# A change to a kernel

A Trainium2 kernel in Tile for eight cores. Each change is traced through the code before it is run; then its result is given, and at the end why.

## The inputs

From the reference program:

~~~python
D_MODEL = 1024
BATCH = 1
SEQ = 512
DEPTH = 1
GRID_W = 64
CTX_LEN = 256
RET_W = D_MODEL // 2
RET_HEADS = 4
RET_HEAD_DIM = RET_W // RET_HEADS
RET_CHUNK = 128
ROPE_BASE = 10000.0
ROPE_FREQS = RET_HEAD_DIM // 4
FNET_W = D_MODEL // 4
FNET_GROUPS = 4
FNET_GROUP_DIM = FNET_W // FNET_GROUPS
GMLP_W = D_MODEL // 4
GMLP_GROUPS = 4
GMLP_GROUP_DIM = GMLP_W // GMLP_GROUPS
GMLP_CHUNK = 128
N_BRANCH = 3
D_FF = 4 * D_MODEL
EPS = 1e-6
IN_W = 4 * RET_W + FNET_W + 2 * GMLP_W + N_BRANCH * D_MODEL
IN_SPLITS = (RET_W, 2 * RET_W, 3 * RET_W, 4 * RET_W, 4 * RET_W + FNET_W,
             4 * RET_W + FNET_W + GMLP_W, 4 * RET_W + FNET_W + 2 * GMLP_W)
kernel_name = "hybrid_retention_fourier_sgu_prefix_dit"
_first_inputs = setup_float32
_narrow_inputs = setup_float32
~~~

## The kernel

This version passes the check below.

~~~python
import numpy as np
import ml_dtypes
from concourse import mybir
import concourse.bass as bass
from concourse.masks import make_identity
BF = mybir.dt.bfloat16
F32 = mybir.dt.float32
ACT = mybir.ActivationFunctionType
ALU = mybir.AluOpType
AX = mybir.AxisListType
C8 = ("core_a", "core_b", "hbm")
GROUPS = [list(range(8))]
EPS = 1e-6
def input_shard_spec():
    ab = ("core_a", "core_b")
    return {
        "c": (None, C8),
        "c_ctx": (C8,),
        "w_mod": (None, C8, None),
        "ret_decay_logit": (None, None, ab),
        "sgu_w_s": (None, ab, None, None),
        "sgu_b_s": (None, ab, None),
        "sgu_norm": (None, ab),
        "w_branch_a": (None, None, C8),
        "w_branch_b": (None, None, C8),
        "w_branch_c": (None, None, C8),
        "w_out": (None, C8, None),
        "w_up": (None, None, C8),
        "w_down": (None, C8, None),
    }
def _tables():
    freqs = 10000.0 ** (-np.arange(32) / 32.0)
    shared = np.zeros((128, 400))
    fa = np.outer(freqs, np.arange(8))
    fb = np.outer(freqs, np.arange(64))
    for q in range(2):
        shared[64 * q:64 * q + 32, 0:8] = np.cos(fa)
        shared[64 * q:64 * q + 32, 8:16] = np.sin(fa)
        shared[64 * q + 32:64 * q + 64, 16:80] = np.cos(fb)
        shared[64 * q + 32:64 * q + 64, 80:144] = np.sin(fb)
    i = np.arange(64)
    shared[i + 64, 144 + i] = -1.0
    shared[i, 144 + i + 64] = 1.0
    jk = np.outer(i, i) * (2 * np.pi / 64)
    shared[0:64, 272:336] = np.cos(jk) / 8.0
    shared[0:64, 336:400] = -np.sin(jk) / 8.0
    per = np.zeros((2, 128, 778))
    p = np.arange(128)
    for half in range(2):
        for res in range(4):
            k = half * 256 + 4 * np.arange(64) + res
            th = (np.outer(p, k) % 512) * (2 * np.pi / 512)
            c, sn = np.cos(th) / np.sqrt(512.0), np.sin(th) / np.sqrt(512.0)
            per[half, :, res * 128:res * 128 + 128] = np.concatenate([c, sn], axis=1)
            if res == 1:
                per[half, :, 512:640] = np.concatenate([-sn, c], axis=1)
            if res == 3:
                per[half, :, 640:768] = np.concatenate([sn, -c], axis=1)
        per[half, :, 768:772] = shared[:, 4 * half:4 * half + 4]
        per[half, :, 772:776] = shared[:, 8 + 4 * half:12 + 4 * half]
        per[half, :, 776] = half * 256
    return shared.astype(ml_dtypes.bfloat16), per.astype(ml_dtypes.bfloat16)
def kernel(tc, ins, outs):
    nc = tc.nc
    V, S, P, T, Y = nc.vector, nc.scalar, nc.gpsimd, nc.tensor, nc.sync
    shared_np, per_np = _tables()
    shared_d = nc.inline_tensor(shared_np, name="shared_tab")
    per_d = nc.inline_tensor(per_np, name="percore_tab")
    from contextlib import ExitStack
    with ExitStack() as es:
        pool = es.enter_context(tc.sbuf_pool(name="sb", bufs=1))
        psp = es.enter_context(tc.psum_pool(name="ps", bufs=8))
        es.enter_context(tc.manual_schedule())
        def sb(shape, dt, name, tag=None):
            return pool.tile(shape, dt, name=name, tag=tag or name)
        cnt = [0]
        def bank(shape=(128, 512), dt=F32):
            cnt[0] += 1
            return psp.tile(list(shape), dt, name=f"bk{cnt[0]}", tag="bk")
        def after(later, earlier, reason="pace"):
            tc.add_manual_dep(later.ins, earlier.ins.name,
                              mybir.DependencyInfo(mybir.DependencyClass.Sync, mybir.DependencyReason.DATA), reason=reason)
        R1 = sb([128, 8, 32], F32, "R1")
        R2 = sb([128, 8, 32], F32, "R2")
        G = sb([128, 8, 512], BF, "G")
        RY = [[sb([128, 8, 128], BF, f"RY{a}{i}") for i in range(2)] for a in range(2)]
        H = [[sb([128, 8, 128], BF, f"H{a}{i}") for i in range(2)] for a in range(2)]
        RV = [[sb([128, 8, 128], BF, f"RV{a}{i}") for i in range(2)] for a in range(2)]
        OG = [sb([128, 8, 256], BF, f"OG{i}") for i in range(2)]
        cc = es.enter_context(tc.collective(
            replica_groups=GROUPS, sems=17,
            shared_outs=[R1[:], R2[:], G[:]] + [t[:] for z in (RY, H, RV) for w in z for t in w] + [o[:] for o in OG]))
        sems = list(cc.sems)
        def gather(dst, src):
            s = sems.pop(0)
            inc = cc.remote_dma_broadcast_einops(dst, src, remote_sem=s, repeat="R p f -> S p R f")
            cc.wait_inc(s, inc, acquire=[dst])
        def a2a(dst, src):
            s = sems.pop(0)
            inc = cc.remote_dma_broadcast_einops(dst, src, remote_sem=s, rearrange="R p S f -> S p R f")
            cc.wait_inc(s, inc, acquire=[dst])
        cT = sb([128, 2], BF, "cT")
        xs = sb([128, 4, 1024], BF, "xs", "xs_h")
        cs = sb([128, 2, 1024], BF, "cs", "cs_h")
        wm = sb([128, 6144], BF, "wm", "wm_dd")
        wk = sb([128, 8, 128], BF, "wk")
        wv = sb([128, 8, 128], BF, "wv")
        wq = sb([128, 8, 128], BF, "wq")
        wg = sb([128, 8, 128], BF, "wg")
        wfuv = sb([128, 8, 3, 64], BF, "wfuv")
        wgt = [sb([128, 8, 128], BF, f"wgt{i}") for i in range(3)]
        per = sb([128, 778], BF, "per")
        sh = sb([128, 400], BF, "sh")
        xo = sb([64, 1024], BF, "xo")
        wa = sb([128, 4, 128], BF, "wa")
        wbc = sb([128, 4, 128], BF, "wbc")
        wo = sb([128, 1024], BF, "wo")
        wup = sb([128, 8, 512], BF, "wup")
        wdn = sb([128, 4, 1024], BF, "wdn")
        xv = ins["x"][0].rearrange("(t p) d -> p t d", p=128)
        win = ins["w_in"][0].rearrange("(k p) n -> p k n", p=128)
        Y.dma_start(out=cT[:, 0:1], in_=ins["c"][0, :].rearrange("(p o) -> p o", o=1))
        S.dma_start(out=cT[:, 1:2], in_=ins["c_ctx"][:].rearrange("(p o) -> p o", o=1))
        wmd = S.dma_start(out=wm[:, 0:2048], in_=ins["w_mod"][0, :, 0:2048])
        S.preload_act_table_set("natural_log_exp_and_others")
        Y.dma_start(out=xs[:, 0, :], in_=xv[:, 0, :])
        for t in range(1, 4):
            Y.dma_start(out=xs[:, t, :], in_=xv[:, t, :])
        pid = Y.partition_id()
        hh = pid // 2
        half_ = pid % 2
        q_ = [wmd]
        def load(out, in_, win_=3, dep=None):
            d = Y.dma_start(out=out, in_=in_)
            if dep is not None:
                after(d, dep)
            elif len(q_) >= win_:
                after(d, q_[-win_])
            q_.append(d)
            return d
        base_b = sb([128, 1], BF, "base_b")
        Y.dma_start(out=base_b[:], in_=per_d[bass.ds(half_, 1), :, 776:777].rearrange("o p f -> p (o f)"))
        load(wk[:], win[:, :, bass.ds(hh * 128 + 512, 128)], dep=wmd)
        load(wv[:], win[:, :, bass.ds(hh * 128 + 1024, 128)])
        load(sh[:], shared_d[:])
        load(per[:], per_d[bass.ds(half_, 1)].rearrange("o p f -> p (o f)"))
        load(cs[:], ins["ctx"][0].rearrange("(t p) d -> p t d", p=128))
        load(wq[:], win[:, :, bass.ds(hh * 128, 128)])
        for b_ in range(3):
            load(wfuv[:, :, b_, :], win[:, :, bass.ds(hh * 64 + 2048 + 256 * b_, 64)])
        load(wg[:], win[:, :, bass.ds(hh * 128 + 1536, 128)])
        for i in range(3):
            load(wgt[i][:], win[:, :, bass.ds(pid * 128 + 2816 + 1024 * i, 128)])
        for a in range(2):
            load(xo[32 * a:32 * a + 32], ins["x"][0, bass.ds(pid * 32 + 256 * a, 32), :])
        load(wa[:], ins["w_branch_a"][0].rearrange("(k p) n -> p k n", p=128))
        load(wbc[0:64], ins["w_branch_b"][0].rearrange("(k p) n -> p k n", p=64))
        load(wbc[64:128], ins["w_branch_c"][0].rearrange("(k p) n -> p k n", p=64))
        load(wo[:], ins["w_out"][0])
        ident = sb([128, 128], BF, "ident")
        make_identity(nc, ident[:])
        vrow1 = sb([24, 128], BF, "vrow1")
        vrow2 = sb([56, 128], BF, "vrow2")
        bm = ins["b_mod"][0].rearrange("(j p) -> j p", p=128)
        P.dma_start(out=vrow1[0:16, :], in_=bm[0:16, :])
        P.dma_start(out=vrow1[16:24, :], in_=ins["g_pre_mix"][0].rearrange("(j p) -> j p", p=128))
        lgt = sb([128, 2], BF, "lgt")
        P.dma_start(out=lgt[:], in_=ins["ret_decay_logit"][0].rearrange("a b -> b a").broadcast_to([128, 2]))
        iot = sb([128, 640], F32, "iot", "iot_a")
        P.iota(iot[:], pattern=[[1, 640]], base=-384, channel_multiplier=-1, allow_small_or_imprecise_dtypes=True)
        wu = sb([128, 512], BF, "wu")
        V.memset(wu[:], 0.0)
        epst = sb([128, 1], F32, "epst")
        V.memset(epst[:], EPS)
        one_d = sb([128, 128], BF, "one_d")
        V.memset(one_d[:], 1.0 / 1024.0)
        one_h = sb([128, 128], BF, "one_h")
        V.memset(one_h[:], 1.0 / 128.0)
        ones = sb([128, 64], BF, "ones")
        V.memset(ones[:], 1.0)
        def rsq(out, in_, bias=None):
            if bias is None:
                S.activation(out=out, in_=in_, func=ACT.Ln)
            else:
                S.activation(out=out, in_=in_, func=ACT.Ln, bias=bias)
            S.activation(out=out, in_=out, func=ACT.Exp, scale=-0.5)
        WB = bank()
        def warm(n, w=512):
            for _ in range(n):
                T.matmul(WB[:, 0:w], lhsT=wu[:, 0:128], rhs=wu[:, 0:w], start=True, stop=True)
        vpid = V.partition_id()
        vhalf = vpid % 2
        ce = sb([128, 2], F32, "ce")
        cb = sb([128, 2], BF, "cb")
        s1 = sb([128, 32], F32, "s1")
        sA = sb([128, 6], F32, "sA")
        sB = sb([128, 6], F32, "sB")
        rr = sb([128, 6], F32, "rr")
        junk = sb([128, 512], BF, "junk")
        junk2 = sb([128, 512], BF, "junk2")
        xb = [None] * 4
        def src(t):
            return xs[:, t, :] if t < 4 else cs[:, t - 4, :]
        def squares(t):
            S.activation(out=junk[:], in_=src(t)[:, 0:512], func=ACT.Square, scale=1.0 / 32.0, accum_out=sA[:, t:t + 1])
            V.scalar_tensor_tensor(out=junk2[:], in0=src(t)[:, 512:1024], scalar=1.0 / 1024.0, in1=src(t)[:, 512:1024],
                                   op0=ALU.mult, op1=ALU.mult, accum_out=sB[:, t:t + 1])
        def rnorm(t):
            c = slice(t, t + 1)
            V.scalar_tensor_tensor(out=sA[:, c], in0=sA[:, c], scalar=EPS, in1=sB[:, c], op0=ALU.add, op1=ALU.add)
            S.activation(out=rr[:, c], in_=sA[:, c], func=ACT.Ln)
            S.activation(out=rr[:, c], in_=rr[:, c], func=ACT.Exp, scale=-0.5)
        def scale_t(t):
            for a in range(2):
                V.tensor_scalar(out=src(t)[:, a * 512:a * 512 + 512], in0=src(t)[:, a * 512:a * 512 + 512], scalar1=rr[:, t:t + 1],
                                scalar2=None, op0=ALU.mult)
        def trans(t):
            for k in range(8):
                T.transpose(xb[k // 2][:, k % 2, t * 128:t * 128 + 128], src(t)[:, k * 128:k * 128 + 128], ident[:])
        warm(8)
        S.activation(out=ce[:], in_=cT[:], func=ACT.Exp, scale=-1.0)
        V.tensor_scalar(out=ce[:], in0=ce[:], scalar1=1.0, scalar2=None, op0=ALU.add)
        V.reciprocal(out=ce[:], in_=ce[:])
        V.tensor_tensor(out=cb[:], in0=cT[:], in1=ce[:], op=ALU.mult)
        squares(0)
        pm = bank([128, 16, 2])
        for j in range(16):
            T.matmul(pm[:, j, :], lhsT=wm[:, j * 128:j * 128 + 128], rhs=cb[:], start=True, stop=True)
        rnorm(0)
        scale_t(0)
        S.copy(out=s1[:], in_=pm[:].rearrange("p a b -> p (a b)"))
        gather(R1[:], s1[:])
        for i in range(4):
            xb[i] = bank([128, 2, 512], BF)
        trans(0)
        squares(1)
        rnorm(1)
        lx = sb([128, 2], F32, "lx")
        la = sb([128, 2], F32, "la")
        lg = sb([128, 2], F32, "lg")
        squares(2)
        scale_t(1)
        squares(3)
        rnorm(2)
        rnorm(3)
        warm(2)
        trans(1)
        scale_t(2)
        V.tensor_scalar(out=lx[:], in0=lgt[:], scalar1=-1.0, scalar2=None, op0=ALU.mult)
        V.tensor_tensor(out=la[:], in0=lx[:], in1=lgt[:], op=ALU.min)
        scale_t(3)
        vp = bank([128, 80], BF)
        T.transpose(vp[:, 0:24], vrow1[:], ident[0:24, 0:24])
        vT = sb([128, 80], F32, "vT")
        S.copy(out=vT[:, 0:24], in_=vp[:, 0:24])
        S.activation(out=la[:], in_=la[:], func=ACT.Exp)
        S.activation(out=la[:], in_=la[:], func=ACT.Ln, bias=1.0)
        warm(1)
        trans(2)
        m1 = sb([128, 32], F32, "m1")
        V.tensor_reduce(out=m1[:], in_=R1[:].rearrange("p r f -> p f r"), axis=AX.X, op=ALU.add)
        m1v = m1[:].rearrange("p (a b) -> p a b", b=2)
        V.tensor_tensor(out=m1v, in0=m1v, in1=vT[:, 0:16].unsqueeze(2).broadcast_to([128, 16, 2]), op=ALU.add)
        V.scalar_tensor_tensor(out=m1v[:, 8:16, :], in0=m1v[:, 8:16, :], scalar=1.0,
                               in1=vT[:, 16:24].unsqueeze(2).broadcast_to([128, 8, 2]), op0=ALU.add, op1=ALU.mult)
        warm(1)
        trans(3)
        warm(2)
        hT = sb([128, 8, 512], BF, "hT")
        hcT = sb([128, 8, 256], BF, "hcT")
        hq = sb([128, 8, 256], BF, "hq")
        nlg = sb([128, 1], F32, "nlg")
        basef = sb([128, 1], F32, "basef")
        bf_ = sb([128, 1], F32, "bf_")
        bb_ = sb([128, 1], F32, "bb_")
        P.tensor_copy(out=basef[:], in_=base_b[:])
        P.tensor_scalar(out=lg[:], in0=lgt[:], scalar1=0.0, scalar2=None, op0=ALU.min)
        P.tensor_tensor(out=lg[:], in0=lg[:], in1=la[:], op=ALU.subtract)
        P.tensor_scalar(out=nlg[:], in0=lg[:, 1:2], scalar1=-1.0, scalar2=None, op0=ALU.mult)
        P.tensor_scalar(out=bf_[:], in0=basef[:], scalar1=256.0, scalar2=lg[:, 0:1], op0=ALU.add, op1=ALU.mult)
        P.tensor_scalar(out=bb_[:], in0=basef[:], scalar1=-512.0, scalar2=nlg[:], op0=ALU.add, op1=ALU.mult)
        def modul(dst, srcp, k, b, eng):
            if eng:
                V.tensor_scalar(out=dst, in0=srcp, scalar1=m1v[:, 8 + k, b:b + 1], scalar2=m1v[:, k, b:b + 1], op0=ALU.mult, op1=ALU.add)
            else:
                S.activation(out=dst, in_=srcp, func=ACT.Identity, scale=m1v[:, 8 + k, b:b + 1], bias=m1v[:, k, b:b + 1])
        KO = (0, 2, 1, 3, 6, 7, 4, 5)
        for k, e in ((2, 1), (0, 0), (3, 1), (1, 0), (6, 1), (4, 0), (7, 1), (5, 1)):
            modul(hT[:, k, :], xb[k // 2][:, k % 2, :], k, 0, e)
        KT = bank()
        VB = bank([128, 4, 128])
        for k in KO:
            T.matmul(KT[:], lhsT=wk[:, k, :], rhs=hT[:, k, :], start=(k == 0), stop=(k == 5))
        for k in range(8):
            for t in range(4):
                T.matmul(VB[:, t, :], lhsT=hT[:, k, t * 128:t * 128 + 128], rhs=wv[:, k, :],
                         start=(k == 0 and t == 0), stop=(k == 7), skip_group_check=True)
        cosT = sb([128, 8, 64], BF, "cosT")
        sinT = sb([128, 8, 64], BF, "sinT")
        def rope_tab(o, a, b0):
            P.tensor_tensor(out=o[:], in0=a.unsqueeze(2).broadcast_to([128, 8, 64]),
                            in1=sh[:, b0:b0 + 64].unsqueeze(1).broadcast_to([128, 8, 64]), op=ALU.add)
        rope_tab(cosT, sh[:, 0:8], 16)
        rope_tab(sinT, sh[:, 8:16], 80)
        ws = sb([128, 128], BF, "ws")
        P.dma_start(out=ws[:], in_=ins["sgu_w_s"][0, 0])
        gnr = sb([128, 64], BF, "gnr")
        P.dma_start(out=gnr[:], in_=ins["sgu_norm"][:].broadcast_to([128, 64]))
        bsc = sb([128, 1], BF, "bsc")
        P.dma_start(out=bsc[:], in_=ins["sgu_b_s"][0, 0].rearrange("(p o) -> p o", o=1))
        M = sb([128, 640], BF, "M")
        MC = sb([128, 384], BF, "MC")
        Dp = sb([128, 640], F32, "Dp", "z0")
        Dn = sb([128, 640], F32, "Dn", "z1")
        F1 = sb([128, 640], BF, "F1")
        F2 = sb([128, 640], BF, "F2")
        E1 = sb([128, 384], BF, "E1")
        E2 = sb([128, 384], BF, "E2")
        DK = 128.0 ** -0.5
        V.tensor_copy(out=hq[:], in_=hT[:, :, bass.ds(vhalf * 256, 256)])
        V.tensor_scalar(out=Dp[:], in0=iot[:], scalar1=basef[:], scalar2=0.0, op0=ALU.add, op1=ALU.max)
        V.tensor_scalar(out=Dn[:], in0=iot[:], scalar1=basef[:], scalar2=0.0, op0=ALU.add, op1=ALU.min)
        S.activation(out=E1[:], in_=iot[:, 256:640], func=ACT.Exp, scale=lg[:, 0:1], bias=bf_[:])
        S.activation(out=E2[:], in_=iot[:, 256:640], func=ACT.Exp, scale=nlg[:], bias=bb_[:])
        ks = sb([128, 512], BF, "ks")
        S.activation(out=ks[:], in_=KT[:], func=ACT.Copy, scale=DK)
        kr = sb([128, 512], BF, "kr")
        kt = sb([128, 512], BF, "kt")
        cosf = cosT[:].rearrange("p a b -> p (a b)")
        sinf = sinT[:].rearrange("p a b -> p (a b)")
        P.tensor_tensor(out=kr[:], in0=ks[:], in1=cosf, op=ALU.mult)
        rot = sh[:, 144:272]
        RK = bank()
        T.matmul(RK[:], lhsT=rot, rhs=ks[:], start=True, stop=True)
        squares(4)
        squares(5)
        S.activation(out=F1[:], in_=Dp[:], func=ACT.Exp, scale=lg[:, 0:1])
        V.scalar_tensor_tensor(out=sA[:, 4:6], in0=sA[:, 4:6], scalar=EPS, in1=sB[:, 4:6], op0=ALU.add, op1=ALU.add)
        rsq(rr[:, 4:6], sA[:, 4:6])
        S.activation(out=F2[:], in_=Dn[:], func=ACT.Exp, scale=nlg[:])
        scale_t(4)
        scale_t(5)
        V.tensor_tensor(out=kt[:], in0=RK[:], in1=sinf, op=ALU.mult)
        P.tensor_tensor(out=MC[:], in0=E1[:], in1=E2[:], op=ALU.add)
        P.tensor_tensor(out=kr[:], in0=kr[:], in1=kt[:], op=ALU.add)
        P.tensor_tensor(out=M[:], in0=F1[:], in1=F2[:], op=ALU.mult)
        bm2 = bm[16:48, :]
        P.dma_start(out=vrow2[0:32, :], in_=bm2)
        for j, nm in enumerate(["g_post_mix", "g_pre_mlp", "g_post_mlp"]):
            P.dma_start(out=vrow2[32 + 8 * j:40 + 8 * j, :], in_=ins[nm][0].rearrange("(j p) -> j p", p=128))
        QB = bank([128, 256])
        for k in range(8):
            T.matmul(QB[:], lhsT=wq[:, k, :], rhs=hq[:, k, :], start=(k == 0), stop=(k == 7))
        cbk = [bank([128, 4, 256], BF) for _ in range(2)]
        KC = (0, 4, 1, 5, 2, 6, 3, 7)
        for t in range(2):
            for k in KC:
                T.transpose(cbk[k // 4][:, k % 4, t * 128:t * 128 + 128], src(4 + t)[:, k * 128:k * 128 + 128], ident[:])
        qs = sb([128, 256], BF, "qs")
        S.copy(out=qs[:], in_=QB[:])
        vv = sb([128, 6, 128], BF, "vv")
        S.copy(out=vv[:, 0:4, :], in_=VB[:])
        for k in range(4):
            modul(hcT[:, k, :], cbk[0][:, k, :], k, 1, 0)
            modul(hcT[:, 4 + k, :], cbk[1][:, k, :], 4 + k, 1, 1)
        RQ = bank([128, 256])
        T.matmul(RQ[:], lhsT=rot, rhs=qs[:], start=True, stop=True)
        UB = bank([128, 256])
        for c in range(2):
            for k in range(8):
                T.matmul(UB[:, 128 * c:128 + 128 * c], lhsT=hq[:, k, c * 128:c * 128 + 128],
                         rhs=wfuv[:, k, 1:3, :].rearrange("p b n -> p (b n)"), start=(k == 0), stop=(k == 7))
        qr = sb([128, 256], BF, "qr")
        qt = sb([128, 256], BF, "qt")
        uvg = sb([128, 256], F32, "uvg")
        ux = sb([128, 256], F32, "ux")
        GC = 2.0 * 0.7978845608028654
        V.tensor_scalar(out=ux[:], in0=UB[:], scalar1=-8.0, scalar2=None, op0=ALU.max)
        V.scalar_tensor_tensor(out=uvg[:], in0=ux[:], scalar=GC * 0.044715, in1=ux[:], op0=ALU.mult, op1=ALU.mult)
        V.scalar_tensor_tensor(out=uvg[:], in0=uvg[:], scalar=GC, in1=ux[:], op0=ALU.add, op1=ALU.mult)
        S.activation(out=uvg[:], in_=uvg[:], func=ACT.Exp, scale=-1.0)
        S.activation(out=uvg[:], in_=uvg[:], func=ACT.Ln, bias=1.0)
        S.activation(out=uvg[:], in_=uvg[:], func=ACT.Exp, scale=-1.0)
        V.tensor_tensor(out=qr[:], in0=qs[:], in1=cosf[:, bass.ds(vhalf * 256, 256)], op=ALU.mult)
        V.tensor_tensor(out=qt[:], in0=RQ[:], in1=sinf[:, bass.ds(vhalf * 256, 256)], op=ALU.mult)
        V.tensor_tensor(out=qr[:], in0=qr[:], in1=qt[:], op=ALU.add)
        CB = bank([128, 4, 128])
        for k in KC:
            T.matmul(CB[:, 0:2, :].rearrange("p a b -> p (a b)"), lhsT=wk[:, k, :], rhs=hcT[:, k, :], start=(k == 0), stop=(k == 7),
                     skip_group_check=True)
            for t in range(2):
                T.matmul(CB[:, 2 + t, :], lhsT=hcT[:, k, t * 128:t * 128 + 128], rhs=wv[:, k, :],
                         start=False, stop=(k == 7), skip_group_check=True)
        kc = sb([128, 256], BF, "kc")
        S.activation(out=kc[:], in_=CB[:, 0:2, :].rearrange("p a b -> p (a b)"), func=ACT.Copy, scale=DK)
        S.copy(out=vv[:, 4:6, :], in_=CB[:, 2:4, :])
        pr = sb([128, 6, 256], BF, "pr")
        def scores(j2):
            b = bank([128, 2, 256])
            for jj in range(2):
                j = 2 * j2 + jj
                lhs = kr[:, j * 128:j * 128 + 128] if j < 4 else kc[:, (j - 4) * 128:(j - 4) * 128 + 128]
                T.matmul(b[:, jj, :], lhsT=lhs, rhs=qr[:], start=True, stop=True)
            return b
        def masked(j2, b):
            for jj in range(2):
                j = 2 * j2 + jj
                mk = M[:, 384 - 128 * j:640 - 128 * j] if j < 4 else MC[:, 128 - 128 * (j - 4):384 - 128 * (j - 4)]
                V.tensor_tensor(out=pr[:, j, :], in0=b[:, jj, :], in1=mk, op=ALU.mult)
        b0 = scores(0)
        b1 = scores(1)
        FB = bank([128, 4, 64])
        for t in range(4):
            for k in range(8):
                T.matmul(FB[:, t, :], lhsT=hT[:, k, t * 128:t * 128 + 128], rhs=wfuv[:, k, 0, :], start=(k == 0), stop=(k == 7))
        b2 = scores(2)
        V.tensor_tensor(out=uvg[:], in0=uvg[:], in1=ux[:], op=ALU.mult)
        uv = uvg[:].rearrange("p (c x n) -> p c x n", c=2, x=2)
        sv = sb([128, 2], F32, "sv")
        for c in range(2):
            V.scalar_tensor_tensor(out=junk2[:, 0:64], in0=uv[:, c, 1, :], scalar=1.0 / 64.0, in1=uv[:, c, 1, :],
                                   op0=ALU.mult, op1=ALU.mult, accum_out=sv[:, c:c + 1])
        masked(0, b0)
        rsq(sv[:], sv[:], epst[:])
        fs = sb([128, 4, 64], F32, "fs")
        fe = sb([128, 2, 64], F32, "fe")
        fd = sb([128, 2, 64], BF, "fd")
        f02 = sb([128, 2, 64], BF, "f02")
        S.copy(out=fs[:], in_=FB[:])
        vn = sb([128, 2, 64], BF, "vn")
        su = sb([128, 2, 64], BF, "su")
        for c in range(2):
            V.scalar_tensor_tensor(out=vn[:, c, :], in0=uv[:, c, 1, :], scalar=sv[:, c:c + 1], in1=gnr[:], op0=ALU.mult, op1=ALU.mult)
        P.tensor_tensor(out=fe[:], in0=fs[:, 0:2, :], in1=fs[:, 2:4, :], op=ALU.add)
        P.tensor_tensor(out=fd[:], in0=fs[:, 0:2, :], in1=fs[:, 2:4, :], op=ALU.subtract)
        P.tensor_tensor(out=f02[:, 0, :], in0=fe[:, 0, :], in1=fe[:, 1, :], op=ALU.add)
        P.tensor_tensor(out=f02[:, 1, :], in0=fe[:, 0, :], in1=fe[:, 1, :], op=ALU.subtract)
        masked(1, b1)
        masked(2, b2)
        wst = sb([128, 128], BF, "wst")
        bw = bank([128, 128], BF)
        T.transpose(bw[:], ws[:], ident[:])
        S.copy(out=wst[:], in_=bw[:])
        bscf = sb([128, 1], F32, "bscf")
        P.tensor_copy(out=bscf[:], in_=bsc[:])
        UG = bank([128, 256])
        for k in range(8):
            T.matmul(UG[:], lhsT=wg[:, k, :], rhs=hq[:, k, :], start=(k == 0), stop=(k == 7))
        SG = bank([128, 2, 64])
        for c in range(2):
            T.matmul(SG[:, c, :], lhsT=wst[:], rhs=vn[:, c, :], start=True, stop=True)
        OT = bank([128, 256])
        for j in range(6):
            T.matmul(OT[:], lhsT=vv[:, j, :], rhs=pr[:, j, :], start=(j == 0), stop=(j == 5))
        pk = sb([128, 512], BF, "pk")
        FP = bank([64, 4, 128])
        T.matmul(FP[:, 1, :], lhsT=fd[:, 0, :], rhs=per[:, 128:256], start=True, stop=False)
        T.matmul(FP[:, 1, :], lhsT=fd[:, 1, :], rhs=per[:, 512:640], start=False, stop=True)
        T.matmul(FP[:, 3, :], lhsT=fd[:, 0, :], rhs=per[:, 384:512], start=True, stop=False)
        T.matmul(FP[:, 3, :], lhsT=fd[:, 1, :], rhs=per[:, 640:768], start=False, stop=True)
        T.matmul(FP[:, 0, :], lhsT=f02[:, 0, :], rhs=per[:, 0:128], start=True, stop=True)
        T.matmul(FP[:, 2, :], lhsT=f02[:, 1, :], rhs=per[:, 256:384], start=True, stop=True)
        th = sb([128, 256], F32, "th")
        gx = sb([128, 256], F32, "gx")
        V.tensor_scalar(out=gx[:], in0=UG[:], scalar1=-40.0, scalar2=None, op0=ALU.max)
        S.activation(out=th[:], in_=gx[:], func=ACT.Exp, scale=-1.0)
        S.activation(out=th[:], in_=th[:], func=ACT.Ln, bias=1.0)
        osq = sb([128, 256], BF, "osq")
        S.activation(out=osq[:], in_=OT[:], func=ACT.Square)
        fp = sb([64, 4, 128], BF, "fp")
        S.copy(out=fp[:], in_=FP[:])
        MS = bank([128, 256])
        T.matmul(MS[:], lhsT=one_h[:], rhs=osq[:], start=True, stop=True)
        ST = bank([128, 256], BF)
        for c in range(2):
            V.scalar_tensor_tensor(out=su[:, c, :], in0=SG[:, c, :], scalar=bscf[:], in1=uv[:, c, 0, :], op0=ALU.add, op1=ALU.mult)
            T.transpose(ST[64:128, c * 128:c * 128 + 128], su[:, c, :], ident[:])
        FO = bank([64, 4, 64])
        T.matmul(FO[:], lhsT=sh[0:64, 272:336], rhs=fp[:, :, 0:64], start=True, stop=False)
        T.matmul(FO[:], lhsT=sh[0:64, 336:400], rhs=fp[:, :, 64:128], start=False, stop=True)
        def gate_mm(i):
            b = bank()
            for k in range(8):
                T.matmul(b[:], lhsT=wgt[i][:, k, :], rhs=hT[:, k, :], start=(k == 0), stop=(k == 7))
            return b
        gate0 = gate_mm(0)
        V.tensor_tensor(out=gx[:], in0=OT[:], in1=gx[:], op=ALU.mult)
        ro = sb([128, 256], F32, "ro")
        S.activation(out=ro[:], in_=MS[:], func=ACT.Ln, bias=epst[:])
        V.tensor_copy(out=pk[64:128, 256:512], in_=ST[64:128, :])
        V.scalar_tensor_tensor(out=th[:], in0=ro[:], scalar=0.5, in1=th[:], op0=ALU.mult, op1=ALU.add)
        S.activation(out=th[:], in_=th[:], func=ACT.Exp, scale=-1.0)
        S.copy(out=pk[0:64, 256:512].rearrange("p (j r) -> p r j", r=4), in_=FO[:])
        pkw = V.tensor_tensor(out=pk[:, 0:256], in0=gx[:], in1=th[:], op=ALU.mult)
        gather(G[:], pk[:])
        S.preload_act_table_set("gelu_apprx_tanh_and_others")
        load(wm[:, 2048:6144], ins["w_mod"][0, :, 2048:6144], dep=pkw)
        J = sb([128, 4, 32], F32, "J")
        for g in range(2):
            P.tensor_tensor(out=J[:, g, :], in0=ident[:, 64 * g:64 * g + 32], in1=ident[:, 64 * g + 32:64 * g + 64], op=ALU.add)
        P.tensor_tensor(out=J[:, 0, :], in0=J[:, 0, :], in1=J[:, 1, :], op=ALU.add)
        for g in range(1, 4):
            P.tensor_copy(out=J[:, g, :], in_=J[:, 0, :])
        gs = []
        for i in range(3):
            b = gate0 if i == 0 else gate_mm(i)
            g_ = sb([128, 512], BF, f"gs{i}")
            S.activation(out=g_[:], in_=b[:], func=ACT.Tanh, scale=0.5)
            V.tensor_scalar(out=g_[:], in0=g_[:], scalar1=0.5, scalar2=0.5, op0=ALU.mult, op1=ALU.add)
            gs.append(g_)
        b = bank([128, 8, 64], BF)
        for k in range(8):
            T.transpose(b[:, k, :], xo[:, k * 128:k * 128 + 128], ident[0:64, 0:64])
        xoT = sb([128, 8, 64], F32, "xoT")
        V.tensor_copy(out=xoT[:], in_=b[:])
        vp2 = bank([128, 56], BF)
        T.transpose(vp2[:], vrow2[:], ident[0:56, 0:56])
        S.copy(out=vT[:, 24:80], in_=vp2[:])
        ma = sb([128, 512], BF, "ma")
        mb = sb([128, 512], BF, "mb")
        mc = sb([128, 512], BF, "mc")
        bbs = sb([128, 512], BF, "bbs")
        bcs = sb([128, 512], BF, "bcs")
        mg = sb([128, 512], BF, "mg")
        ddy = [[sb([128, 8, 4, 32], BF, f"ddy{a}{pp}") for pp in range(2)] for a in range(2)]
        s2 = sb([128, 32], F32, "s2")
        br = []
        for a in range(2):
            BA, BB, BC = bank([128, 256]), bank([128, 256]), bank([128, 256])
            br.append(BA)
            cols = slice(a * 256, a * 256 + 256)
            for h in range(4):
                T.matmul(BB[:], lhsT=wbc[0:64, h, :], rhs=G[0:64, 2 * h + a, 256:512], start=(h == 0), stop=(h == 3))
                T.matmul(BC[:], lhsT=wbc[64:128, h, :], rhs=G[64:128, 2 * h + a, 256:512], start=(h == 0), stop=(h == 3))
            S.copy(out=bbs[:, cols], in_=BB[:])
            S.copy(out=bcs[:, cols], in_=BC[:])
            for h in range(4):
                T.matmul(BA[:], lhsT=wa[:, h, :], rhs=G[:, 2 * h + a, 0:256], start=(h == 0), stop=(h == 3))
            maw = V.tensor_tensor(out=ma[:, cols], in0=br[a][:], in1=gs[0][:, cols], op=ALU.mult)
            V.tensor_tensor(out=mb[:, cols], in0=bbs[:, cols], in1=gs[1][:, cols], op=ALU.mult)
            V.tensor_tensor(out=mc[:, cols], in0=bcs[:, cols], in1=gs[2][:, cols], op=ALU.mult)
            V.tensor_tensor(out=mb[:, cols], in0=mb[:, cols], in1=mc[:, cols], op=ALU.add)
            V.tensor_tensor(out=mg[:, cols], in0=ma[:, cols], in1=mb[:, cols], op=ALU.add)
        S.preload_act_table_set("natural_log_exp_and_others")
        def yproj(a):
            for pp in range(2):
                for q2 in range(2):
                    b = bank([128, 2, 8, 32])
                    for qq in range(2):
                        ct = 2 * (2 * q2 + qq) + pp
                        T.matmul(b[:, qq].rearrange("p s t -> p (s t)"), lhsT=wo[:, ct * 128:ct * 128 + 128], rhs=mg[:, a * 256:a * 256 + 256],
                                 start=True, stop=True)
                    dst = ddy[a][pp][:, :, 2 * q2:2 * q2 + 2, :].rearrange("p s q t -> p q s t")
                    if q2 == 0:
                        V.tensor_copy(out=dst, in_=b[:])
                    else:
                        yw = S.copy(out=dst, in_=b[:])
                a2a(RY[a][pp][:], ddy[a][pp][:].rearrange("p s q t -> p s (q t)"))
            return yw
        yproj(0)
        pm2 = bank([128, 32])
        for j in range(32):
            T.matmul(pm2[:, j:j + 1], lhsT=wm[:, 2048 + j * 128:2176 + j * 128], rhs=cb[:, 0:1], start=True, stop=True)
        S.copy(out=s2[:], in_=pm2[:])
        gather(R2[:], s2[:])
        s2w = yproj(1)
        load(wup[:], ins["w_up"][0].rearrange("(k p) n -> p k n", p=128), dep=s2w)
        m2 = sb([128, 32], F32, "m2")
        V.tensor_reduce(out=m2[:], in_=R2[:].rearrange("p r f -> p f r"), axis=AX.X, op=ALU.add)
        V.tensor_tensor(out=m2[:], in0=m2[:], in1=vT[:, 24:56], op=ALU.add)
        def nat(ap):
            return ap.rearrange("p (q b) -> p b q", b=2)
        def st(ap):
            return ap.rearrange("p (b q) -> p b q", b=2)
        gg1 = sb([128, 8], F32, "gg1")
        V.tensor_tensor(out=st(gg1[:]), in0=nat(m2[:, 0:8]), in1=nat(vT[:, 56:64]), op=ALU.mult)
        sc2 = sb([128, 8], F32, "sc2")
        V.scalar_tensor_tensor(out=st(sc2[:]), in0=nat(m2[:, 16:24]), scalar=1.0, in1=nat(vT[:, 64:72]), op0=ALU.add, op1=ALU.mult)
        sh2 = sb([128, 8], BF, "sh2")
        V.tensor_copy(out=sh2[:], in_=m2[:, 8:16])
        gg2 = sb([128, 8], F32, "gg2")
        V.tensor_tensor(out=gg2[:], in0=m2[:, 24:32], in1=vT[:, 72:80], op=ALU.mult)
        dg = sb([128, 8, 128], BF, "dg")
        for ct in range(8):
            P.tensor_scalar(out=dg[:, ct, :], in0=ident[:], scalar1=gg2[:, ct:ct + 1], scalar2=None, op0=ALU.mult)
        def bc_t(v, n):
            return v.unsqueeze(1).broadcast_to([128, n, 32])
        def bc_c(v):
            return v.unsqueeze(2).broadcast_to([128, v.shape[1], 32])
        def two(shape, dt, name):
            return [sb(shape, dt, f"{name}{a}") for a in range(2)]
        sq, sqx = two([128, 8, 32], BF, "sq"), two([128, 8, 32], BF, "sqx")
        yg, hx, x1b = two([128, 8, 32], BF, "yg"), two([128, 8, 32], BF, "hx"), two([128, 8, 32], BF, "x1b")
        x1 = two([128, 8, 32], F32, "x1")
        h2 = two([128, 8, 32], BF, "h2")
        re_, ry, rx = two([128, 32], F32, "re"), two([128, 32], BF, "ry"), two([128, 32], BF, "rx")
        MST = [None, None]
        def yfold(a):
            for pp in range(2):
                t4 = slice(4 * pp, 4 * pp + 4)
                YB = bank([128, 128])
                YBv = YB[:].rearrange("p (q t) -> p q t", q=4)
                for r in range(8):
                    T.matmul(YB[:], lhsT=ident[:], rhs=RY[a][pp][:, r, :], start=(r == 0), stop=(r == 7))
                S.activation(out=sq[a][:, t4, :], in_=YBv, func=ACT.Square)
                V.tensor_tensor(out=yg[a][:, t4, :], in0=YBv, in1=bc_c(gg1[:, t4]), op=ALU.mult)
        def ystat(a):
            MST[a] = bank([128, 2, 32])
            for sl in range(8):
                T.matmul(MST[a][:, 0, :], lhsT=one_d[:], rhs=sq[a][:, sl, :], start=(sl == 0), stop=(sl == 7))
            rsq_(MST[a][:, 0, :], ry[a], a)
        def rsq_(src_, dst, a):
            S.activation(out=re_[a][:], in_=src_, func=ACT.Ln, bias=epst[:])
            S.activation(out=dst[:], in_=re_[a][:], func=ACT.Exp, scale=-0.5)
        def resid(a):
            V.tensor_tensor(out=yg[a][:], in0=yg[a][:], in1=bc_t(ry[a][:], 8), op=ALU.mult)
            V.tensor_tensor(out=x1[a][:].rearrange("p (b q) t -> p b q t", b=2), in0=yg[a][:].rearrange("p (b q) t -> p b q t", b=2),
                            in1=xoT[:, :, 32 * a:32 * a + 32].rearrange("p (q b) t -> p b q t", b=2), op=ALU.add)
            S.activation(out=sqx[a][:], in_=x1[a][:], func=ACT.Square)
            P.tensor_copy(out=x1b[a][:], in_=x1[a][:])
            V.tensor_tensor(out=hx[a][:], in0=x1[a][:], in1=bc_c(sc2[:]), op=ALU.mult)
        def xstat(a):
            for sl in range(8):
                T.matmul(MST[a][:, 1, :], lhsT=one_d[:], rhs=sqx[a][:, sl, :], start=(sl == 0), stop=(sl == 7))
            rsq_(MST[a][:, 1, :], rx[a], a)
        def send(a):
            for pp in range(2):
                t4 = slice(4 * pp, 4 * pp + 4)
                w = V.tensor_tensor(out=h2[a][:, t4, :], in0=hx[a][:, t4, :], in1=bc_t(rx[a][:], 4), op=ALU.mult)
                gather(H[a][pp][:], h2[a][:, t4, :].rearrange("p q t -> p (q t)"))
            return w
        yfold(0)
        ystat(0)
        yfold(1)
        resid(0)
        ystat(1)
        xstat(0)
        resid(1)
        send(0)
        xstat(1)
        lasth = send(1)
        load(wdn[:], ins["w_down"][0].rearrange("(k p) n -> p k n", p=128), dep=lasth)
        ubp = bank([128, 4])
        for f in range(4):
            for k in range(8):
                T.matmul(ubp[:, f:f + 1], lhsT=wup[:, k, f * 128:f * 128 + 128], rhs=sh2[:, k:k + 1], start=(k == 0), stop=(k == 7))
        ub = sb([128, 4], F32, "ub")
        S.copy(out=ub[:], in_=ubp[:])
        GB = bank([128, 256])
        for pp in range(2):
            for q in range(4):
                T.matmul(GB[32 * q:32 * q + 32, pp * 128:pp * 128 + 128], lhsT=ones[:, 0:32], rhs=dg[:, 2 * q + pp, :], start=True, stop=True)
        grow = sb([128, 256], BF, "grow")
        S.copy(out=grow[:], in_=GB[:])
        ar = sb([128, 2, 4, 256], BF, "ar")
        aa = sb([128, 2, 4, 256], BF, "aa")
        def up(a):
            UPB = [bank([128, 2, 256]) for _ in range(2)]
            for pp in range(2):
                for q in range(4):
                    for f in range(4):
                        T.matmul(UPB[f // 2][:, f % 2, :], lhsT=wup[:, 2 * q + pp, f * 128:f * 128 + 128],
                                 rhs=H[a][pp][:, :, 32 * q:32 * q + 32], start=(pp == 0 and q == 0 and f % 2 == 0),
                                 stop=(pp == 1 and q == 3), skip_group_check=True)
            for f in range(4):
                S.activation(out=ar[:, a, f, :], in_=UPB[f // 2][:, f % 2, :], func=ACT.Relu, bias=ub[:, f:f + 1])
                V.tensor_tensor(out=aa[:, a, f, :], in0=ar[:, a, f, :], in1=ar[:, a, f, :], op=ALU.mult)
        dda = [[sb([128, 8, 4, 32], BF, f"dda{a}{pp}", f"ddy{a}{pp}") for pp in range(2)] for a in range(2)]
        ssz = sb([128, 2, 2], F32, "ssz")
        sz1 = sb([128, 2], F32, "sz1")
        gz_ = two([128, 256], F32, "gz")
        x1t = two([128, 256], BF, "x1t")
        rze = sb([128, 2], F32, "rze")
        rz = sb([128, 2], F32, "rz")
        oo = two([128, 256], BF, "oo")
        def down(a, pp, q2):
            b = bank([128, 2, 8, 32])
            for qq in range(2):
                ct = 2 * (2 * q2 + qq) + pp
                for f in range(4):
                    T.matmul(b[:, qq].rearrange("p s t -> p (s t)"), lhsT=wdn[:, f, ct * 128:ct * 128 + 128], rhs=aa[:, a, f, :],
                             start=(f == 0), stop=(f == 3))
            dst = dda[a][pp][:, :, 2 * q2:2 * q2 + 2, :].rearrange("p s q t -> p q s t")
            if q2 == 0:
                V.tensor_copy(out=dst, in_=b[:])
            else:
                S.copy(out=dst, in_=b[:])
                a2a(RV[a][pp][:], dda[a][pp][:].rearrange("p s q t -> p s (q t)"))
        def fold(a, pp):
            Y2 = bank([128, 128])
            for r in range(8):
                for q in range(4):
                    T.matmul(Y2[32 * q:32 * q + 32, :], lhsT=RV[a][pp][:, r, 32 * q:32 * q + 32], rhs=ident[:], start=(r == 0), stop=(r == 7))
            S.activation(out=junk[:, 0:128], in_=Y2[:], func=ACT.Square, scale=1.0 / 32.0, accum_out=ssz[:, a, pp:pp + 1])
            V.tensor_tensor(out=gz_[a][:, pp * 128:pp * 128 + 128], in0=Y2[:], in1=grow[:, pp * 128:pp * 128 + 128], op=ALU.mult)
        def residt(a):
            XT = bank([128, 256], BF)
            for pp in range(2):
                for q in range(4):
                    T.transpose(XT[32 * q:32 * q + 32, pp * 128:pp * 128 + 128], x1b[a][:, 4 * pp + q, :], ident[:])
            V.tensor_copy(out=x1t[a][:], in_=XT[:])
        def zstat(a):
            V.tensor_tensor(out=sz1[:, a:a + 1], in0=ssz[:, a, 0:1], in1=ssz[:, a, 1:2], op=ALU.add)
            ZB = bank([128, 1])
            T.matmul(ZB[:], lhsT=J[:].rearrange("p a b -> p (a b)"), rhs=sz1[:, a:a + 1], start=True, stop=True)
            S.activation(out=rze[:, a:a + 1], in_=ZB[:], func=ACT.Ln, bias=epst[:])
            S.activation(out=rz[:, a:a + 1], in_=rze[:, a:a + 1], func=ACT.Exp, scale=-0.5)
        def fin(a):
            V.scalar_tensor_tensor(out=oo[a][:], in0=gz_[a][:], scalar=rz[:, a:a + 1], in1=x1t[a][:], op0=ALU.mult, op1=ALU.add)
            gather(OG[a][:], oo[a][:])
            for q in range(4):
                (Y if a == 0 or q % 2 == 0 else S).dma_start(
                    out=outs[0][0, 256 * a:256 * a + 256, 256 * q:256 * q + 256].rearrange("(r t) n -> t r n", t=32),
                    in_=OG[a][32 * q:32 * q + 32])
        residt(0)
        residt(1)
        up(0)
        up(1)
        for pp in range(2):
            for q2 in range(2):
                down(0, pp, q2)
        down(1, 0, 0)
        down(1, 0, 1)
        fold(0, 0)
        down(1, 1, 0)
        fold(0, 1)
        down(1, 1, 1)
        zstat(0)
        fin(0)
        fold(1, 0)
        fold(1, 1)
        zstat(1)
        fin(1)
~~~

## The check

Each version is built for the chip and then run in the instruction-level simulator with its race detector on. The run must end, and the outputs must be finite and agree with the reference within bounds. A version can fail by a data race, a semaphore race, a deadlock, NaN or inf, wrong values, a read of memory that it has not written, or a refusal by the build. The simulator fills memory that was never written with NaN and refuses most reads of bytes that still belong to an earlier tile. Tile gives a tile its slot at its first write; tiles of one tag take their slots in the order in which the code first writes them, while other ready work may be reordered; a deadlock over slots is found when the kernel is built. The race detector takes semaphore waits and drains, with what follows from them, as order. Queue order serves between TensorE's matmuls and transposes, except in the row-tile case below; on another engine it does not order a compute instruction's write after an earlier compute instruction's read, whatever the distance. It also counts as data races, when nothing orders them, two engines on one PSUM bank and 32-partition quadrant, reads included; two matmuls from different row tiles of one tiling mode into one bank and quadrant; and two Pool instructions in which different Q7 cores both read or both write the same 16 partitions, the cores being counted from each operand's start partition. A wait on an engine's compute instruction covers its earlier compute instructions. Most reads of SBUF or PSUM bytes last written under another tensor's name are refused, padding included.

## Change 1, to the kernel above

~~~diff
--- before.py
+++ after.py
@@ -217,7 +217,7 @@
         def trans(t):
             for k in range(8):
                 T.transpose(xb[k // 2][:, k % 2, t * 128:t * 128 + 128], src(t)[:, k * 128:k * 128 + 128], ident[:])
-        warm(8)
+        warm(12)
         S.activation(out=ce[:], in_=cT[:], func=ACT.Exp, scale=-1.0)
         V.tensor_scalar(out=ce[:], in0=ce[:], scalar1=1.0, scalar2=None, op0=ALU.add)
         V.reciprocal(out=ce[:], in_=ce[:])
@@ -243,7 +243,7 @@
         squares(3)
         rnorm(2)
         rnorm(3)
-        warm(2)
+        warm(3)
         trans(1)
         scale_t(2)
         V.tensor_scalar(out=lx[:], in0=lgt[:], scalar1=-1.0, scalar2=None, op0=ALU.mult)
@@ -255,7 +255,7 @@
         S.copy(out=vT[:, 0:24], in_=vp[:, 0:24])
         S.activation(out=la[:], in_=la[:], func=ACT.Exp)
         S.activation(out=la[:], in_=la[:], func=ACT.Ln, bias=1.0)
-        warm(1)
+        warm(2)
         trans(2)
         m1 = sb([128, 32], F32, "m1")
         V.tensor_reduce(out=m1[:], in_=R1[:].rearrange("p r f -> p f r"), axis=AX.X, op=ALU.add)
@@ -318,10 +318,9 @@
         E2 = sb([128, 384], BF, "E2")
         DK = 128.0 ** -0.5
         V.tensor_copy(out=hq[:], in_=hT[:, :, bass.ds(vhalf * 256, 256)])
-        V.tensor_scalar(out=Dp[:], in0=iot[:], scalar1=basef[:], scalar2=0.0, op0=ALU.add, op1=ALU.max)
-        V.tensor_scalar(out=Dn[:], in0=iot[:], scalar1=basef[:], scalar2=0.0, op0=ALU.add, op1=ALU.min)
         S.activation(out=E1[:], in_=iot[:, 256:640], func=ACT.Exp, scale=lg[:, 0:1], bias=bf_[:])
-        S.activation(out=E2[:], in_=iot[:, 256:640], func=ACT.Exp, scale=nlg[:], bias=bb_[:])
+        squares(4)
+        squares(5)
         ks = sb([128, 512], BF, "ks")
         S.activation(out=ks[:], in_=KT[:], func=ACT.Copy, scale=DK)
         kr = sb([128, 512], BF, "kr")
@@ -332,22 +331,17 @@
         rot = sh[:, 144:272]
         RK = bank()
         T.matmul(RK[:], lhsT=rot, rhs=ks[:], start=True, stop=True)
-        squares(4)
-        squares(5)
-        S.activation(out=F1[:], in_=Dp[:], func=ACT.Exp, scale=lg[:, 0:1])
         V.scalar_tensor_tensor(out=sA[:, 4:6], in0=sA[:, 4:6], scalar=EPS, in1=sB[:, 4:6], op0=ALU.add, op1=ALU.add)
         rsq(rr[:, 4:6], sA[:, 4:6])
-        S.activation(out=F2[:], in_=Dn[:], func=ACT.Exp, scale=nlg[:])
+        V.tensor_scalar(out=Dp[:], in0=iot[:], scalar1=basef[:], scalar2=0.0, op0=ALU.add, op1=ALU.max)
+        V.tensor_scalar(out=Dn[:], in0=iot[:], scalar1=basef[:], scalar2=0.0, op0=ALU.add, op1=ALU.min)
+        S.activation(out=E2[:], in_=iot[:, 256:640], func=ACT.Exp, scale=nlg[:], bias=bb_[:])
+        S.activation(out=F1[:], in_=Dp[:], func=ACT.Exp, scale=lg[:, 0:1])
         scale_t(4)
         scale_t(5)
         V.tensor_tensor(out=kt[:], in0=RK[:], in1=sinf, op=ALU.mult)
         P.tensor_tensor(out=MC[:], in0=E1[:], in1=E2[:], op=ALU.add)
         P.tensor_tensor(out=kr[:], in0=kr[:], in1=kt[:], op=ALU.add)
-        P.tensor_tensor(out=M[:], in0=F1[:], in1=F2[:], op=ALU.mult)
-        bm2 = bm[16:48, :]
-        P.dma_start(out=vrow2[0:32, :], in_=bm2)
-        for j, nm in enumerate(["g_post_mix", "g_pre_mlp", "g_post_mlp"]):
-            P.dma_start(out=vrow2[32 + 8 * j:40 + 8 * j, :], in_=ins[nm][0].rearrange("(j p) -> j p", p=128))
         QB = bank([128, 256])
         for k in range(8):
             T.matmul(QB[:], lhsT=wq[:, k, :], rhs=hq[:, k, :], start=(k == 0), stop=(k == 7))
@@ -358,11 +352,13 @@
                 T.transpose(cbk[k // 4][:, k % 4, t * 128:t * 128 + 128], src(4 + t)[:, k * 128:k * 128 + 128], ident[:])
         qs = sb([128, 256], BF, "qs")
         S.copy(out=qs[:], in_=QB[:])
-        vv = sb([128, 6, 128], BF, "vv")
-        S.copy(out=vv[:, 0:4, :], in_=VB[:])
         for k in range(4):
             modul(hcT[:, k, :], cbk[0][:, k, :], k, 1, 0)
             modul(hcT[:, 4 + k, :], cbk[1][:, k, :], 4 + k, 1, 1)
+        S.activation(out=F2[:], in_=Dn[:], func=ACT.Exp, scale=nlg[:])
+        P.tensor_tensor(out=M[:], in0=F1[:], in1=F2[:], op=ALU.mult)
+        vv = sb([128, 6, 128], BF, "vv")
+        S.copy(out=vv[:, 0:4, :], in_=VB[:])
         RQ = bank([128, 256])
         T.matmul(RQ[:], lhsT=rot, rhs=qs[:], start=True, stop=True)
         UB = bank([128, 256])
@@ -420,7 +416,10 @@
         for c in range(2):
             V.scalar_tensor_tensor(out=junk2[:, 0:64], in0=uv[:, c, 1, :], scalar=1.0 / 64.0, in1=uv[:, c, 1, :],
                                    op0=ALU.mult, op1=ALU.mult, accum_out=sv[:, c:c + 1])
-        masked(0, b0)
+        b0s = sb([128, 2, 256], BF, "b0s", "cosT")
+        S.copy(out=b0s[:], in_=b0[:])
+        for jj in range(2):
+            P.tensor_tensor(out=pr[:, jj, :], in0=b0s[:, jj, :], in1=M[:, 384 - 128 * jj:640 - 128 * jj], op=ALU.mult)
         rsq(sv[:], sv[:], epst[:])
         fs = sb([128, 4, 64], F32, "fs")
         fe = sb([128, 2, 64], F32, "fe")
@@ -436,7 +435,6 @@
         P.tensor_tensor(out=f02[:, 0, :], in0=fe[:, 0, :], in1=fe[:, 1, :], op=ALU.add)
         P.tensor_tensor(out=f02[:, 1, :], in0=fe[:, 0, :], in1=fe[:, 1, :], op=ALU.subtract)
         masked(1, b1)
-        masked(2, b2)
         wst = sb([128, 128], BF, "wst")
         bw = bank([128, 128], BF)
         T.transpose(bw[:], ws[:], ident[:])
@@ -446,6 +444,10 @@
         UG = bank([128, 256])
         for k in range(8):
             T.matmul(UG[:], lhsT=wg[:, k, :], rhs=hq[:, k, :], start=(k == 0), stop=(k == 7))
+        th = sb([128, 256], F32, "th")
+        gx = sb([128, 256], F32, "gx")
+        V.tensor_scalar(out=gx[:], in0=UG[:], scalar1=-40.0, scalar2=None, op0=ALU.max)
+        masked(2, b2)
         SG = bank([128, 2, 64])
         for c in range(2):
             T.matmul(SG[:, c, :], lhsT=wst[:], rhs=vn[:, c, :], start=True, stop=True)
@@ -460,9 +462,6 @@
         T.matmul(FP[:, 3, :], lhsT=fd[:, 1, :], rhs=per[:, 640:768], start=False, stop=True)
         T.matmul(FP[:, 0, :], lhsT=f02[:, 0, :], rhs=per[:, 0:128], start=True, stop=True)
         T.matmul(FP[:, 2, :], lhsT=f02[:, 1, :], rhs=per[:, 256:384], start=True, stop=True)
-        th = sb([128, 256], F32, "th")
-        gx = sb([128, 256], F32, "gx")
-        V.tensor_scalar(out=gx[:], in0=UG[:], scalar1=-40.0, scalar2=None, op0=ALU.max)
         S.activation(out=th[:], in_=gx[:], func=ACT.Exp, scale=-1.0)
         S.activation(out=th[:], in_=th[:], func=ACT.Ln, bias=1.0)
         osq = sb([128, 256], BF, "osq")
@@ -493,8 +492,10 @@
         S.copy(out=pk[0:64, 256:512].rearrange("p (j r) -> p r j", r=4), in_=FO[:])
         pkw = V.tensor_tensor(out=pk[:, 0:256], in0=gx[:], in1=th[:], op=ALU.mult)
         gather(G[:], pk[:])
-        S.preload_act_table_set("gelu_apprx_tanh_and_others")
         load(wm[:, 2048:6144], ins["w_mod"][0, :, 2048:6144], dep=pkw)
+        P.dma_start(out=vrow2[0:32, :], in_=bm[16:48, :])
+        for j, nm in enumerate(["g_post_mix", "g_pre_mlp", "g_post_mlp"]):
+            P.dma_start(out=vrow2[32 + 8 * j:40 + 8 * j, :], in_=ins[nm][0].rearrange("(j p) -> j p", p=128))
         J = sb([128, 4, 32], F32, "J")
         for g in range(2):
             P.tensor_tensor(out=J[:, g, :], in0=ident[:, 64 * g:64 * g + 32], in1=ident[:, 64 * g + 32:64 * g + 64], op=ALU.add)
@@ -505,43 +506,42 @@
         for i in range(3):
             b = gate0 if i == 0 else gate_mm(i)
             g_ = sb([128, 512], BF, f"gs{i}")
-            S.activation(out=g_[:], in_=b[:], func=ACT.Tanh, scale=0.5)
-            V.tensor_scalar(out=g_[:], in0=g_[:], scalar1=0.5, scalar2=0.5, op0=ALU.mult, op1=ALU.add)
+            gz = sb([128, 512], F32, f"gzz{i}", "gzz")
+            V.tensor_scalar(out=gz[:], in0=b[:], scalar1=-40.0, scalar2=None, op0=ALU.max)
+            S.activation(out=gz[:], in_=gz[:], func=ACT.Exp, scale=-1.0)
+            S.activation(out=gz[:], in_=gz[:], func=ACT.Ln, bias=1.0)
+            S.activation(out=g_[:], in_=gz[:], func=ACT.Exp, scale=-1.0)
             gs.append(g_)
         b = bank([128, 8, 64], BF)
         for k in range(8):
             T.transpose(b[:, k, :], xo[:, k * 128:k * 128 + 128], ident[0:64, 0:64])
         xoT = sb([128, 8, 64], F32, "xoT")
-        V.tensor_copy(out=xoT[:], in_=b[:])
+        bxo = b
         vp2 = bank([128, 56], BF)
         T.transpose(vp2[:], vrow2[:], ident[0:56, 0:56])
-        S.copy(out=vT[:, 24:80], in_=vp2[:])
         ma = sb([128, 512], BF, "ma")
         mb = sb([128, 512], BF, "mb")
         mc = sb([128, 512], BF, "mc")
-        bbs = sb([128, 512], BF, "bbs")
-        bcs = sb([128, 512], BF, "bcs")
         mg = sb([128, 512], BF, "mg")
         ddy = [[sb([128, 8, 4, 32], BF, f"ddy{a}{pp}") for pp in range(2)] for a in range(2)]
         s2 = sb([128, 32], F32, "s2")
-        br = []
+        brs = []
         for a in range(2):
             BA, BB, BC = bank([128, 256]), bank([128, 256]), bank([128, 256])
-            br.append(BA)
+            brs.append((BA, BB, BC))
             cols = slice(a * 256, a * 256 + 256)
             for h in range(4):
                 T.matmul(BB[:], lhsT=wbc[0:64, h, :], rhs=G[0:64, 2 * h + a, 256:512], start=(h == 0), stop=(h == 3))
                 T.matmul(BC[:], lhsT=wbc[64:128, h, :], rhs=G[64:128, 2 * h + a, 256:512], start=(h == 0), stop=(h == 3))
-            S.copy(out=bbs[:, cols], in_=BB[:])
-            S.copy(out=bcs[:, cols], in_=BC[:])
             for h in range(4):
                 T.matmul(BA[:], lhsT=wa[:, h, :], rhs=G[:, 2 * h + a, 0:256], start=(h == 0), stop=(h == 3))
-            maw = V.tensor_tensor(out=ma[:, cols], in0=br[a][:], in1=gs[0][:, cols], op=ALU.mult)
-            V.tensor_tensor(out=mb[:, cols], in0=bbs[:, cols], in1=gs[1][:, cols], op=ALU.mult)
-            V.tensor_tensor(out=mc[:, cols], in0=bcs[:, cols], in1=gs[2][:, cols], op=ALU.mult)
-            V.tensor_tensor(out=mb[:, cols], in0=mb[:, cols], in1=mc[:, cols], op=ALU.add)
-            V.tensor_tensor(out=mg[:, cols], in0=ma[:, cols], in1=mb[:, cols], op=ALU.add)
-        S.preload_act_table_set("natural_log_exp_and_others")
+            V.tensor_tensor(out=mb[:, cols], in0=BB[:], in1=gs[1][:, cols], op=ALU.mult)
+            V.tensor_tensor(out=ma[:, cols], in0=BA[:], in1=gs[0][:, cols], op=ALU.mult)
+            V.tensor_tensor(out=mb[:, cols], in0=mb[:, cols], in1=ma[:, cols], op=ALU.add)
+        for a in range(2):
+            cols = slice(a * 256, a * 256 + 256)
+            V.tensor_tensor(out=mc[:, cols], in0=brs[a][2][:], in1=gs[2][:, cols], op=ALU.mult)
+            V.tensor_tensor(out=mg[:, cols], in0=mb[:, cols], in1=mc[:, cols], op=ALU.add)
         def yproj(a):
             for pp in range(2):
                 for q2 in range(2):
@@ -564,6 +564,8 @@
         S.copy(out=s2[:], in_=pm2[:])
         gather(R2[:], s2[:])
         s2w = yproj(1)
+        S.copy(out=vT[:, 24:80], in_=vp2[:])
+        V.tensor_copy(out=xoT[:], in_=bxo[:])
         load(wup[:], ins["w_up"][0].rearrange("(k p) n -> p k n", p=128), dep=s2w)
         m2 = sb([128, 32], F32, "m2")
         V.tensor_reduce(out=m2[:], in_=R2[:].rearrange("p r f -> p f r"), axis=AX.X, op=ALU.add)
@@ -603,7 +605,12 @@
                 for r in range(8):
                     T.matmul(YB[:], lhsT=ident[:], rhs=RY[a][pp][:, r, :], start=(r == 0), stop=(r == 7))
                 S.activation(out=sq[a][:, t4, :], in_=YBv, func=ACT.Square)
-                V.tensor_tensor(out=yg[a][:, t4, :], in0=YBv, in1=bc_c(gg1[:, t4]), op=ALU.mult)
+                ybs.append((a, t4, YBv))
+        def ygain(a):
+            for a_, t4, YBv in ybs:
+                if a_ == a:
+                    V.tensor_tensor(out=yg[a][:, t4, :], in0=YBv, in1=bc_c(gg1[:, t4]), op=ALU.mult)
+        ybs = []
         def ystat(a):
             MST[a] = bank([128, 2, 32])
             for sl in range(8):
@@ -631,12 +638,16 @@
             return w
         yfold(0)
         ystat(0)
+        ygain(0)
         yfold(1)
         resid(0)
         ystat(1)
+        ygain(1)
         xstat(0)
+        warm(2)
+        send(0)
         resid(1)
-        send(0)
+        warm(2)
         xstat(1)
         lasth = send(1)
         load(wdn[:], ins["w_down"][0].rearrange("(k p) n -> p k n", p=128), dep=lasth)
~~~

### Trace

1. Hunks in order.
 - `warm(8)`→`warm(12)`, `warm(2)`→`warm(3)`, `warm(1)`→`warm(2)`: more TensorE writes to bank `WB`.
 - Mask block: `squares(4)`, `squares(5)` go earlier; `Dp`, `Dn`, `E2`, `F1` later (tags z0, z1). `M` and the `vrow2` DMAs leave this place.
 - `F2`, then `M`, then the `vv` copy of `VB` come after the `hcT` modulation.
 - `masked(0, b0)` becomes a ScalarE copy to `b0s` (tag `cosT`) and two Pool multiplies.
 - `gx` and `masked(2, b2)` move to just after the `UG` matmuls.
 - The gelu table preload goes; the `vrow2` DMAs land after `gather(G[:], pk[:])`.
 - Gates: Tanh becomes max, Exp, Ln, Exp through `gz` (tag `gzz`, fp32). `bxo` and `vp2` stay in PSUM until after `yproj(1)`.
 - Branches: `bbs` and `bcs` go; VectorE reads BB, BA, BC directly. The second table preload goes.
 - `ygain` is split from `yfold`; `send(0)` moves before `resid(1)`; two late `warm(2)` are added.

2. Warm matmuls. `T.matmul(WB[:, 0:w], lhsT=wu..., start=True, stop=True)` reads `wu`, set by `V.memset(wu[:], 0.0)`. Nothing reads `WB`, and every write is a full K=128 matmul on TensorE. The material effect is lifetime: `WB` was last written after `trans(3)` and is now written after `xstat(0)` and `resid(1)`. It therefore holds one of 8 slots through the middle of the kernel, which step 8 counts.

3. Mask block. `squares(4)` and `squares(5)` read `cs`, loaded earlier, and write `sA[:, 4:6]` and `sB[:, 4:6]` before the combining `scalar_tensor_tensor`. `Dp` and `Dn` read `iot` and `basef` and precede `F1` and `F2`. `E2` precedes `MC`. `F2` reads `Dn` and precedes `M`, whose first readers are the new Pool multiplies. `rr` is written by `rsq` before `scale_t(4)`. Every producer stands before its consumer. No later tile takes tag z0 or z1, so the longer life of `Dn` costs nothing.

4. The `vv` move. `VB` is now read after the modulations, still before `CB` feeds `vv[:, 4:6, :]` and before `OT` reads `vv`. `VB` stays live across `QB` and both `cbk` banks: WB, VB, QB, cbk0, cbk1 make 5.

5. `b0s`. Does its slot still hold a needed `cosT`? `cosT` is 8·64·2 = 1024 bytes and `b0s` is 2·256·2 = 1024 bytes. Readers of `cosf` are the Pool `kr` multiply and the VectorE `qr` multiply, both ahead of `S.copy(out=b0s[:], in_=b0[:])`. Nothing reads `cosf` later. The copy fills all of `b0s` before Pool reads it, so no byte is read under the old name.
 Pool cannot touch PSUM, as the Trainium skill's PSUM page states; here its operands are `b0s`, `M` and `pr`, all SBUF. For jj=0 the mask is columns 384:640, for jj=1 256:512, matching `masked`. Pool writes `pr` 0 and 1, VectorE writes 2 to 5, and `OT` reads all six later. The Pool operands start at partition 0, so each Q7 core keeps its own 16 partitions. The extra bf16 rounding of scores is about 0.4 percent, of the order of the existing bf16 `pr`.

6. `gx` and `masked(2)`. `UG` is complete before `V.tensor_scalar(out=gx[:], in0=UG[:]...)`. `b2` is held a little longer: WB, b2, UG are three live. `th` is still first written by the later Exp. No order inverts.

7. Gates. `gz = max(b, -40)`, then exp(-gz) ≤ about 2.4e17, ln(1+·), exp(-·): this is sigmoid, equal to 0.5·tanh(x/2)+0.5. Large positive gates give exp→0 and result 1, with no infinity. Without the gelu preload, Tanh is absent too; Exp, Ln, Square, Copy, Relu and Identity all run elsewhere under `natural_log_exp_and_others`. `gz` has one slot for three tiles; tile i is last read by the Exp to `g_`, before tile i+1 is written. Space: `gzz` adds 2048 bytes, while `bbs` and `bcs` give back 1024 each; net zero.

8. PSUM slots, walked in program order, `WB` always counted.
 - Start: WB, xb0–3, vp (pm freed): 6.
 - `scores`: WB, b0, b1, FB, b2: 5.
 - Before the gather: WB, OT, MS, ST, FO, gate0: 6.
 - Gate loop: WB plus one at a time.
 - After it: WB, bxo, vp2: 3. Branch a=0 adds BB, BC, BA: 6. BB and BA are freed by `mb` and `ma`; BC stays. Branch a=1 adds three: WB, bxo, vp2, BC0, BB1, BC1, BA1 = 7.
 - The second loop frees both BC. `yproj(0)`, `pm2`, `yproj(1)` each peak at 4. Then `vp2` and `bxo` are freed.
 - Tail: WB, YB, YB, MST0 = 4; then WB, MST0, YB, YB, MST1 = 5.
 The peak is 7 of 8, and every release stands earlier in the code than the write that needs it. Would a strict rotation of slots strand `WB` or `bxo`? Slots are taken from a pool of free ones at first write, so a long-lived tile only removes one slot. No slot cycle appears.

9. Branch sums. `mb` takes BB·gs1, `ma` BA·gs0, then their sum; `mc` takes BC·gs2 and `mg` adds it. All three products are present for both halves. Each VectorE instruction has one PSUM input, inside the PSUM page's limit of one. `BB` (rows 0–63) and `BC` (rows 64–127) have different banks. No remaining line uses `bbs`, `bcs`, `br` or `maw`.

10. Late copies. `vrow2` rows 0:32 and 32:56 are all loaded before `T.transpose(vp2[:], vrow2[:], ...)`. `vT[:, 24:80]` is written before `m2`, `gg1`, `sc2` and `gg2` read it; earlier readers use only 0:24. `xoT` is written before `resid`. `s2w` remains the ScalarE copy returned by `yproj(1)`.

11. Tail. `ybs = []` is bound before `yfold(0)` runs, though below the definitions that close over it. `ygain(0)` handles the two entries with a=0, `ygain(1)` the two with a=1, each before its `resid`. ScalarE Square and VectorE gain read the same bank; Tile serialises two engines on one bank within a tensor, so the wider separation adds no collision. `xstat(0)` follows `resid(0)` and `xstat(1)` follows `resid(1)`. `send(0)` needs `hx[0]` and `rx[0]`, both ready.

12. Semaphores. Pops stay R1, G, RY00, RY01, R2, RY10, RY11, then four H, four RV, two OG: 17 for `sems=17`. `send(0)` still precedes `send(1)`, each with its own semaphores. If a wait now stands ahead of `resid(1)`, each core's first H send depends only on half a=0 and earlier collectives, so no core waits for something a peer can send only afterwards.

13. Weighing. No step leaves a fault. The riskiest new access is `b0s` in the old `cosT` slot, closed by the `qr` multiply standing before its copy; the second risk is the late `warm(2)` holding `WB`, closed by the peak of 7 banks. A clean run is the expected result, with some doubt left on slot handling.

Verdict before the run: it passes the check (chance of passing: 86 in 100).

### Result

The version passed the check.

## Why change 1 passed

A near version read memory that it had not written, or went out of bounds:

~~~text
concourse.bass_interp.WorkerFailure: Worker process crashed during simulation: 1 (exit code 1), 2 (exit code 1), 3 (exit code 1), 4 (exit code 1), 5 (exit code 1), 6 (exit code 1), 7 (exit code 1), 8 (exit code 1)
Worker 1 raised RuntimeError: Attempt to read data for sbuf tensor F2_408 (id: 84) accessed memory that's uninitialized
(The other workers' errors are in this exception's `raised`, and on stderr.)
~~~

From that version to this one:

~~~diff
--- before.py
+++ after.py
@@ -343,5 +343,4 @@
         P.tensor_tensor(out=MC[:], in0=E1[:], in1=E2[:], op=ALU.add)
         P.tensor_tensor(out=kr[:], in0=kr[:], in1=kt[:], op=ALU.add)
-        P.tensor_tensor(out=M[:], in0=F1[:], in1=F2[:], op=ALU.mult)
         QB = bank([128, 256])
         for k in range(8):
@@ -358,4 +357,5 @@
             modul(hcT[:, 4 + k, :], cbk[1][:, k, :], 4 + k, 1, 1)
         S.activation(out=F2[:], in_=Dn[:], func=ACT.Exp, scale=nlg[:])
+        P.tensor_tensor(out=M[:], in0=F1[:], in1=F2[:], op=ALU.mult)
         vv = sb([128, 6, 128], BF, "vv")
         S.copy(out=vv[:, 0:4, :], in_=VB[:])
~~~

The change moves `S.activation(out=F2[:], in_=Dn[:], func=ACT.Exp, scale=nlg[:])` from the mask block to after the `hcT` modulations. That is where it could most easily have broken, because `M` is built from `F2`. The line that keeps it right is `P.tensor_tensor(out=M[:], in0=F1[:], in1=F2[:], op=ALU.mult)`, which moved too and stands directly after the `F2` activation.

In the near version that Pool line stayed after the `kr` addition, ahead of `F2`'s only write. Its run stopped with "Attempt to read data for sbuf tensor F2_408 ... accessed memory that's uninitialized". The message names the tensor and not the instruction. The only printed reader of `F2` is the `M` multiply, and its place is all that differs.

The deciding rule is the check's: most reads of memory not yet written are refused, and this Pool read of `F2` is one of them. Tile orders a read after writes that the code has already issued, so a later activation cannot serve it.

In the passing version ScalarE writes all 640 columns of `F2`, then Pool reads them, a dependency that Tile synchronises. `Dn` and `F1` are written earlier, and `M` is first read later, by the multiplies with `b0s`.

The trace in hindsight. Step 3 decided it: "`F2` reads `Dn` and precedes `M`, whose first readers are the new Pool multiplies", which is the order the near version lacked. Step 13 ranked `b0s` and the held `WB` as the riskiest instead; both closings stand. Recounts agree: `cosT` and `b0s` are 1024 bytes each, the walked bank peak is 7 of 8, and 17 semaphores are popped. Step 8 leans on Tile taking any free slot, described behaviour rather than a printed line. The pass settles the doubt on slot handling for this build and the accuracy doubt on `b0s` for the test's inputs; hardware was not run.

To carry over. When a producer such as an activation is moved later in a Tile kernel, find every reader of its output and check that each now stands after the new place of the write.
